# A change to a kernel

A Trainium2 kernel in raw Bass. Each change is traced through the code before it is run; then its result is given, and at the end why.

## The inputs

From the reference program:

~~~python
D_MODEL = 1024
BATCH = 1
SEQ = 512
DEPTH = 1
HEAD_DIM = 64
ATTN_GROUPS = ((128, 1), (512, 4), (2048, 16))
HEADS_PER_GROUP = 4
N_ATTN_HEADS = HEADS_PER_GROUP * len(ATTN_GROUPS)
ATTN_WIDTH = N_ATTN_HEADS * HEAD_DIM
BLK = 128
ROPE_THETA = 10000.0
SGU_CHUNK = 128
SGU_GROUPS = 12
SGU_GROUP_DIM = 64
SGU_WIDTH = SGU_GROUPS * SGU_GROUP_DIM
IN_WIDTH = 3 * ATTN_WIDTH + 2 * SGU_WIDTH + 2 * D_MODEL
SPLITS = (ATTN_WIDTH, 2 * ATTN_WIDTH, 3 * ATTN_WIDTH, 3 * ATTN_WIDTH + 2 * SGU_WIDTH, 3 * ATTN_WIDTH + 2 * SGU_WIDTH + D_MODEL)
N_EXPERTS = 32
TOP_K = 4
D_EXPERT = D_MODEL
SWIGLU_LIMIT = 7.0
SWIGLU_ALPHA = 1.702
MOE_BLOCK = 128
EPS = 1e-6
NEG_INF = -1e30
kernel_name = "hybrid_dilated_attn_sgu_moe"
_drawn_inputs = setup_inputs
def setup_inputs(seed: int = 0) -> dict:
    key = jax.random.key(seed)
    ks = jax.random.split(key, 20)
    f32 = jnp.float32
    nrm = lambda k, shape, scale: jax.random.normal(k, shape, f32) * scale
    x = jax.random.normal(ks[0], (BATCH, SEQ, D_MODEL), f32)
    offset = jax.random.randint(ks[1], (BATCH, 1), 0, 1024, dtype=jnp.int32)
    positions = offset + jnp.arange(SEQ, dtype=jnp.int32)[None, :]
    return {
        "x": x,
        "positions": positions,
        "norm1_g": 1.0 + nrm(ks[2], (DEPTH, D_MODEL), 0.02),
        "w_in": nrm(ks[3], (DEPTH, D_MODEL, IN_WIDTH), D_MODEL ** -0.5),
        "q_norm_g": 1.0 + nrm(ks[4], (DEPTH, HEAD_DIM), 0.02),
        "k_norm_g": 1.0 + nrm(ks[5], (DEPTH, HEAD_DIM), 0.02),
        "sgu_ln_g": 1.0 + nrm(ks[6], (DEPTH, SGU_WIDTH), 0.02),
        "sgu_ln_b": nrm(ks[7], (DEPTH, SGU_WIDTH), 0.02),
        "w_spatial": nrm(ks[8], (DEPTH, SGU_GROUPS, SGU_CHUNK, SGU_CHUNK), SGU_CHUNK ** -0.5),
        "b_spatial": 1.0 + nrm(ks[9], (DEPTH, SGU_GROUPS, SGU_CHUNK), 0.1),
        "w_branch_a": nrm(ks[10], (DEPTH, ATTN_WIDTH, D_MODEL), ATTN_WIDTH ** -0.5),
        "w_branch_b": nrm(ks[11], (DEPTH, SGU_WIDTH, D_MODEL), SGU_WIDTH ** -0.5),
        "w_out": nrm(ks[12], (DEPTH, D_MODEL, D_MODEL), D_MODEL ** -0.5),
        "norm2_g": 1.0 + nrm(ks[13], (DEPTH, D_MODEL), 0.02),
        "w_router": nrm(ks[14], (DEPTH, D_MODEL, N_EXPERTS), D_MODEL ** -0.5),
        "b_router": nrm(ks[15], (DEPTH, N_EXPERTS), 0.01),
        "w_gate_up": nrm(ks[16], (DEPTH, N_EXPERTS, D_MODEL, 2 * D_EXPERT), D_MODEL ** -0.5),
        "b_gate_up": nrm(ks[17], (DEPTH, N_EXPERTS, 2 * D_EXPERT), 0.01),
        "w_down": nrm(ks[18], (DEPTH, N_EXPERTS, D_EXPERT, D_MODEL), D_EXPERT ** -0.5),
        "b_down": nrm(ks[19], (DEPTH, N_EXPERTS, D_MODEL), 0.01),
    }
def setup_inputs(seed=0):
    import zlib
    import numpy as np
    out = dict(_drawn_inputs(seed))
    spreads = {}
    factors = {'q_norm_g': 5.157, 'k_norm_g': 7.281, 'b_gate_up': 8.0, 'b_down': 8.0, 'sgu_ln_b': 3.037}
    for name, (base, spread) in spreads.items():
        noise = np.random.default_rng([zlib.crc32(name.encode()), seed]).standard_normal(out[name].shape)
        drawn = base * np.exp(spread * noise) if base else spread * noise
        out[name] = __import__('jax').numpy.asarray(drawn.astype(out[name].dtype))
    for name, factor in factors.items():
        out[name] = (out[name] * factor).astype(out[name].dtype)
    return out
~~~

## The kernel

This version passes the check below. Parts that the changes do not touch are left out, as marked.

~~~python
from contextlib import ExitStack
import numpy as np
import concourse.bass as bass
from concourse import mybir
P = 128
F32 = mybir.dt.float32
I32 = mybir.dt.int32
U32 = mybir.dt.uint32
ALU = mybir.AluOpType
# ... lines 10 to 15 stand in the diff
class Steps:
    def __init__(self, eng, sem, before=0):
        self.eng, self.sem, self.before, self.n = eng, sem, before, 0
# ... lines 19 to 22 left out
def hybrid_layer(nc, x, positions, norm1_g, w_in, q_norm_g, k_norm_g, sgu_ln_g, sgu_ln_b, w_spatial,
                 b_spatial, w_branch_a, w_branch_b, w_out, norm2_g, w_router, b_router, w_gate_up,
                 b_gate_up, w_down, b_down, out):
    _, T, D = x.shape
    TT = T // P
    KD = D // P
    HD = q_norm_g.shape[1]
    HALF = HD // 2
    AW = w_branch_a.shape[1]
# ... lines 32 to 34 left out
    HPG = HEADS // GROUPS
    GW = HPG * HD
    SG = w_spatial.shape[1]
    SW = SG * HD
    E = w_router.shape[2]
    F = w_down.shape[2]
    KF = F // P
    TOPK = 4
    CW = 256
    PAIRS = D // CW
# ... lines 45 to 48 left out
    LIMIT, ALPHA = 7.0, 1.702
    COL_V = 3 * AW + SW
    COL_U = 3 * AW
    COL_GA = 3 * AW + 2 * SW
# ... lines 53 to 58 stand in the diff
        def sem(name):
            return ctx.enter_context(nc.semaphore(name))
        SLOT = 2 * F
        ring = sb("ring", [P, RING, SLOT])
        flat = ring[:, :, :].rearrange("p s n -> p (s n)")
        qk = flat[:, 0:2 * TT * AW].rearrange("p (k t n) -> p k t n", k=2, t=TT)
        at = 2 * TT * AW
# ... lines 66 to 78 left out
        work = sb("work", [P, 20480])
        o_x, o_h, o_qk, o_a, o_s = 0, 4096, 8192, 14336, 17408
        xs = work[:, o_x:o_x + TT * D].rearrange("p (t n) -> p t n", t=TT)
        hT = work[:, o_h:o_h + KD * T].rearrange("p (k t) -> p k t", k=KD)
        qkT = work[:, o_qk:o_qk + 12 * T].rearrange("p (k t) -> p k t", k=12)
        mergedT = work[:, o_qk:o_qk + KD * T].rearrange("p (k t) -> p k t", k=KD)
# ... lines 85 to 99 stand in the diff
        act = work[:, o_h + 3 * D:o_h + 4 * D].rearrange("p (k c) -> p k c", k=KF)
        sel = work[:, o_a + TT * D:o_a + TT * D + TT * P].rearrange("p (t c) -> p t c", t=TT)
        aux_at = o_a + TT * D + TT * P
        aux = work[:, aux_at:aux_at + TT * E * 2].rearrange("p (t e a) -> p t e a", t=TT, e=E)
        hot_at = aux_at + TT * E * 2
        hot = work[:, hot_at:hot_at + TT * TOPK * E].rearrange("p (t k e) -> p t k e", t=TT, k=TOPK)
        hotg_at = hot_at + TT * TOPK * E
        hotg = work[:, hotg_at:hotg_at + TT * TOPK * E].rearrange("p (t k e) -> p t k e", t=TT, k=TOPK)
        assert hotg_at + TT * TOPK * E <= 20480
# ... lines 109 to 115 stand in the diff
        wspT = sb("wspT", [P, SG, P])
        cos_t = sb("cos_t", [P, 8, HALF])
        sin_t = sb("sin_t", [P, 8, HALF])
# ... lines 119 to 125 stand in the diff
        bsp = sb("bsp", [P, SG])
        g1 = sb("g1", [P, KD])
        pos_i = sb("pos_i", [P, 8], I32)
# ... lines 129 to 133 left out
        mstat = sb("mstat", [P, 12, HPG])
        nmstat = sb("nmstat", [P, 12, HPG])
        lstat = sb("lstat", [P, 12, HPG])
# ... lines 137 to 143 stand in the diff
        idx = sb("idx", [P, 1], U32)
        scf = sc[:, :, :].rearrange("p a n -> p (a n)")
# ... lines 146 to 154 left out
        nblk = scf[:, 544:576]
        scan = scf[:, 576:576 + 96].rearrange("p (a n) -> p a n", a=2)
# ... lines 157 to 170 stand in the diff
        s_chunk = [sem(f"chunk_loaded{s}") for s in range(4)]
        consts = sem("consts_made")
# ... lines 173 to 191 left out
        out_done, out_read = sem("out_done"), sem("out_read")
# ... lines 193 to 198 left out
        s_slot = [sem(f"slot_loaded{s}") for s in range(RING)]
        slot_used = sem("slot_used")
# ... lines 201 to 208 stand in the diff
        pos = positions[0]
        smalls = [
            (pos_i[:, 0:4], pos.rearrange("(j p) -> p j", p=P)),
            (pos_i[:, 4:8], pos.rearrange("(p j) -> p j", p=P)),
            (g1[:, :], norm1_g[0].rearrange("(k p) -> p k", p=P)),
            (qkg[:, 0, :], q_norm_g[0].partition_broadcast(P)),
            (qkg[:, 1, :], k_norm_g[0].partition_broadcast(P)),
# ... lines 216 to 229 stand in the diff
            return [u % 4 - 1, u % 4] if 0 < u < 4 else [u % 4]
        def unit_width(u):
# ... lines 232 to 264 left out
        def _(sp):
            for t in range(TT):
                sp.dma_start(xs[:, t, :], x[0, t * P:(t + 1) * P, :]).then_inc(s_x, 16)
            last = {}
            for n in range(CHUNKS):
                w, c, k = chunk_src(n)
                s = chunk_slot(n)
                if s in last:
                    sp.wait_ge(*chunk_used(last[s]))
                last[s] = n
                sp.dma_start(stream[s][:, 0:k * CW].rearrange("p (k n) -> p k n", k=k),
# ... lines 276 to 281 stand in the diff
                if s < KD:
                    return ring[:, s, :], gate_up[s * P:(s + 1) * P, :]
# ... lines 284 to 286 left out
            for s in range(RING):
                if s >= KD:
# ... lines 289 to 295 stand in the diff
            items = sp.value_load(meta_i[0:1, 3 * MI:3 * MI + 1], min_val=E, max_val=E + 15)
            with sp.Fori(1, items) as i:
                e = sp.value_load(meta_i[0:1, bass.ds(i, 1)], min_val=0, max_val=E - 1)
                gu = w_gate_up[0, bass.ds(e, 1)].rearrange("e k n -> (e k) n")
# ... lines 300 to 306 stand in the diff
                        sp.wait_ge(slot_used, (i - 1) * (RING - 2) + s + 1 - (s > KD - 1))
                    sp.dma_start(*slot_copy(s, gu, dn)).then_inc(s_slot[s], 16)
            sp.wait_ge(y_added, items * 16)
            sp.dma_start(out[0], y_acc[0:T, :]).then_inc(out_stored, 16)
            sp.wait_ge(out_stored, 16)
        @block.gpsimd
        def _(pool):
            step = Steps(pool, pool_step)
            pool.sem_inc(rows_free, 1)
            pool.sem_inc(merged, 1)
            step(pool.memset(ident[:, :], 0.0))
            pool.affine_select(out=ident[:, :], in_=ident[:, :], compare_op=ALU.not_equal, fill=1.0, base=0,
                               pattern=[[-1, P]], channel_multiplier=1).then_inc(consts, 1)
            step(pool.memset(ones[:, :], 1.0))
            pool.affine_select(out=upper[:, :], in_=ones[:, :], compare_op=ALU.is_gt, fill=0.0, base=0,
                               pattern=[[1, P]], channel_multiplier=-1)
# ... lines 323 to 326 left out
            pool.affine_select(out=wsp_raw, in_=wsp_raw, compare_op=ALU.is_ge, fill=0.0, base=0,
                               pattern=[[0, SG], [-1, P]], channel_multiplier=1).then_inc(consts, 1)
            step(pool.memset(band[:, :], 0.0))
            step(pool.affine_select(out=band[:, :], in_=band[:, :], compare_op=ALU.is_ge, fill=NEG, base=P,
                                    pattern=[[-1, 2 * P]], channel_multiplier=1))
            step(pool.affine_select(out=band[:, :], in_=band[:, :], compare_op=ALU.is_ge, fill=NEG, base=0,
                                    pattern=[[1, 2 * P]], channel_multiplier=-1))
            pool.iota(dist, pattern=[[-1, P]], base=T, channel_multiplier=1)
            pool.iota(iota_e[:, :], pattern=[[1, E]], base=0, channel_multiplier=0,
# ... lines 336 to 341 stand in the diff
            pool.affine_select(out=pick[:, :, :].rearrange("p i (a d) -> p i a d", a=2),
                               in_=pick[:, :, :].rearrange("p i (a d) -> p i a d", a=2),
                               compare_op=ALU.is_equal, fill=0.0, base=0,
                               pattern=[[-1, 2], [-2, 2], [0, HD]], channel_multiplier=1).then_inc(consts, 1)
            for kind in range(2):
                for t in range(TT):
                    pool.wait_ge(scaled, kind * TT + t + 1)
                    v = qk[:, kind, t, :].rearrange("p (h d) -> p h d", d=HD)
                    pool.tensor_tensor(v, v, qkg[:, kind, :].unsqueeze(1).to_broadcast([P, HEADS, HD]),
                                       ALU.mult).then_inc(gained, 1)
            for t in range(TT):
                pool.wait_ge(ln_scaled, t + 1)
                step(pool.tensor_tensor(ztok[:, t, :], ztok[:, t, :], lnb[:, 0, :], ALU.mult))
                pool.tensor_tensor(ztok[:, t, :], ztok[:, t, :], lnb[:, 1, :], ALU.add).then_inc(ln_done, 1)
            with pool.Fori(0, PAIRS) as i:
                for jj in range(2):
                    pool.wait_ge(part_b, 2 * i + jj + 1)
                    m = mergedT[:, bass.ds(2 * i + jj, 1), :].rearrange("p a t -> p (a t)")
                    pool.tensor_tensor(m, m, pt[:, jj * T:jj * T + T], ALU.add).then_inc(merged, 1)
# ... lines 361 to 376 stand in the diff
        def _(ae):
            ae.sem_inc(yrow_ready, 1)
            for dst, src in smalls:
                ae.dma_start(dst, src, allow_slow_non_contiguous=True).then_inc(s_small, 16)
# ... lines 381 to 389 left out
            for b in range(SETUP):
                ae.wait_ge(setup_t, b + 1)
                src = bank[:, 4 + b % 4, :]
# ... lines 393 to 400 left out
            ae.sem_inc(proj_read, 2)
            for kind in range(3):
                for g in range(GROUPS):
                    for t in range(TT):
                        n = kind * 12 + g * TT + t
                        ae.wait_ge(proj_done, n + 1)
                        dst = (qk[:, kind] if kind < 2 else vtok)[:, t, g * GW:(g + 1) * GW]
                        ae.copy(dst, bank[:, n % 2, 0:CW]).then_inc(proj_read, 1)
# ... lines 409 to 424 left out
            for s in range(SLOTS):
# ... lines 426 to 429 left out
                if s < 24:
                    ae.wait_ge(proj_done, 36 + s + 1)
                    c, t = divmod(s, TT)
                    dst = ztok if c < 3 else utok
# ... lines 434 to 444 left out
            for a in range(2):
                for g in range(GROUPS):
                    ae.wait_ge(ml_t, 3 * a + g + 1)
                    src, dst = bank[0:HPG, 2 + 3 * a + g, :], mlrow[:, a, g, :]
                    if g > 0:
                        dst = dst.rearrange("p (m s) -> p s m", s=4)
                        src = src.rearrange("p (s m) -> p s m", s=4)
                    ae.copy(dst, src).then_inc(ml_e, 1)
            ae.wait_ge(gexp_in, 1)
            ae.activation(wrow, wrow, ACT.Exp, scale=SCALE).then_inc(gexp, 1)
            for k in range(KA):
                ae.wait_ge(sgu_t, k + 1)
                ae.copy(sguT[:, k, :], bank[:, 2 + k, :]).then_inc(sgu_e, 1)
            ae.sem_inc(gate_read, 4)
            with ae.Fori(0, PAIRS) as i:
                for ab in range(2):
                    for jj in range(2):
# ... lines 462 to 464 left out
                        ae.activation(sc[:, ab, jj * T:jj * T + T], bank[:, 4 * jj + ab, :],
                                      ACT.Sigmoid).then_inc(gate_read, 1)
            for t in range(TT):
                ae.wait_ge(out_read, 4 * (PAIRS - 1) + t + 1)
# ... lines 469 to 472 left out
            for t in range(TT):
                ae.wait_ge(hf_t, t + 1)
                b = 2 * (t % 2)
                ae.copy(hfT[:, :, t * P:(t + 1) * P].rearrange("p (a k) c -> p a k c", a=2),
# ... lines 477 to 482 stand in the diff
                        bank[:, 6 + half, :].rearrange("p (k c) -> p k c", k=4)).then_inc(gather_read, 1)
            ae.wait_ge(meta_loaded, 1)
            items = ae.value_load(meta_i[0:1, 3 * MI:3 * MI + 1], min_val=E, max_val=E + 15)
# ... lines 486 to 506 stand in the diff
            ve.wait_ge(consts, 4)
            step(ve.tensor_scalar(dist, dist, 3, None, ALU.bitwise_and))
# ... lines 509 to 511 left out
            ve.tensor_scalar(rs[:, :], ss[:, :], 1.0 / D, EPS, ALU.mult, ALU.add).then_inc(rms_var, 1)
            ve.wait_ge(rms_root, 1)
            step(ve.reciprocal(rs[:, :], rs[:, :]))
            for t in range(TT):
                ve.tensor_scalar(xr[:, t, :], xs[:, t, :], rs[:, t:t + 1], None, ALU.mult).then_inc(xr_ready, 1)
# ... lines 517 to 522 left out
            for which, dst in ((0, trig[:, 2]), (1, trig[:, 3])):
# ... lines 524 to 526 left out
                src = ang
                for part in TWO_PI:
                    step(ve.scalar_tensor_tensor(out=dst, in0=n_t, scalar=-part, in1=src, op0=ALU.mult, op1=ALU.add))
                    src = dst
                step(ve.tensor_scalar(dst, dst, 0.5 * float(np.pi) * which, PI_IN, ALU.add, ALU.min))
                step(ve.tensor_scalar(dst, dst, -PI_IN, None, ALU.max))
            ve.sem_inc(trig_ready, 1)
            for k in range(KD):
                ve.wait_ge(hT_t, k + 1)
                ve.tensor_scalar(hT[:, k, :], bank[:, k % 4, :], g1[:, k:k + 1], None, ALU.mult).then_inc(hT_e, 1)
# ... lines 537 to 610 left out
            for g in range(SG):
                ve.wait_ge(mix_done, g + 1)
                u_g = utok[:, :, g * HD:(g + 1) * HD]
                ve.scalar_tensor_tensor(out=u_g, in0=bank[:, g % 2, 0:TT * HD].rearrange("p (t d) -> p t d", t=TT),
                                        scalar=bsp[:, g:g + 1], in1=u_g, op0=ALU.add, op1=ALU.mult).then_inc(mix_read, 1)
# ... lines 616 to 619 left out
            ve.tensor_tensor(wrow, mr, mrow.unsqueeze(1).to_broadcast([HPG, GROUPS, T]), ALU.subtract).then_inc(gexp_in, 1)
# ... lines 621 to 625 left out
            ve.tensor_tensor(wrow, wrow, drow.unsqueeze(1).to_broadcast([HPG, GROUPS, T]), ALU.mult).then_inc(wrow_ready, 1)
            for k in range(KA):
                ve.wait_ge(spread_done, k + 1)
                ve.tensor_tensor(attnT[:, k, :], attnT[:, k, :], bank[:, 2 + k, :], ALU.mult).then_inc(spread_read, 1)
            ve.sem_inc(y_read, 4)
            with ve.Fori(0, PAIRS) as i:
                for ab in range(2):
                    for jj in range(2):
# ... lines 634 to 636 left out
                        if ab == 0:
                            dst = mergedT[:, bass.ds(2 * i + jj, 1), :].rearrange("p a t -> p (a t)")
                        else:
                            dst = pt[:, jj * T:jj * T + T]
# ... lines 641 to 644 left out
                        if ab == 1:
                            ve.wait_ge(y_read, n + 1 + 4)
                            ve.sem_inc(part_b, 1)
            for c in range(PAIRS):
                for t in range(TT):
# ... lines 650 to 652 left out
                    ve.tensor_tensor(v, v, bank[:, n % 2, 0:CW], ALU.add).then_inc(out_read, 1)
            ve.wait_ge(rms2_sum, TT)
            ve.tensor_scalar(rs[:, :], ss[:, :], 1.0 / D, EPS, ALU.mult, ALU.add).then_inc(rms2_var, 1)
            ve.wait_ge(rms2_root, 1)
            step(ve.reciprocal(rs[:, :], rs[:, :]))
            ve.wait_ge(s_g2, 16)
            for t in range(TT):
                ve.scalar_tensor_tensor(out=hf[:, t, :], in0=xs[:, t, :], scalar=rs[:, t:t + 1], in1=g2b,
                                        op0=ALU.mult, op1=ALU.mult).then_inc(hf_ready, 1)
            ve.wait_ge(logit_done, 1)
            step(ve.tensor_tensor(lg, bank[:, 4, 0:TT * E].rearrange("p (t e) -> p t e", t=TT),
# ... lines 664 to 675 left out
            ve.tensor_reduce(chosen, hot.rearrange("p t k e -> p t e k"), AX_X, ALU.add).then_inc(chosen_ready, 1)
            ve.wait_ge(topexp, 1)
            step(ve.tensor_reduce(gsum, ge, AX_X, ALU.add))
            step(ve.reciprocal(gsum, gsum))
# ... lines 680 to 686 stand in the diff
            ve.tensor_scalar(posm, posm, -1.0, None, ALU.add)
            step(ve.tensor_copy(cnt, bank[:, 5, TT * E:TT * E + E]))
# ... lines 689 to 704 left out
            step(ve.scalar_tensor_tensor(out=cmpn, in0=iota_e[:, :], scalar=meta[:, 0:1], in1=cnt,
                                         op0=ALU.is_equal, op1=ALU.mult))
# ... lines 707 to 774 stand in the diff
            for b in range(SETUP):
                if b >= 4:
                    pe.wait_ge(setup_e, b - 3)
                for a in range(4):
                    dst = bank[:, 4 + b % 4, :]
# ... lines 780 to 796 left out
            pe.wait_ge(setup_e, SETUP)
# ... lines 798 to 907 left out
            pe.wait_ge(merged, 2 * PAIRS + 1)
            pe.wait_ge(gate_read, 4 + 4 * PAIRS)
            for c in range(PAIRS):
                w = stream[c].rearrange("p (k n) -> p k n", k=KD)
                pe.wait_ge(s_chunk[c], 16 * chunk_turn[15 + 4 * PAIRS + c])
                for t in range(TT):
                    n = c * TT + t
                    if n >= 2:
                        pe.wait_ge(out_read, n - 1)
# ... lines 917 to 920 left out
            pe.wait_ge(out_read, 4 * PAIRS)
# ... lines 922 to 939 left out
                              start=(s == 0), stop=(s == t))
            for s in range(TT):
# ... lines 942 to 947 stand in the diff
            ins.then_inc(metarow_done, 1)
            pe.wait_ge(meta_loaded, 1)
            items = pe.value_load(meta_i[0:1, 3 * MI:3 * MI + 1], min_val=E, max_val=E + 15)
            def by_width(cls, work_at):
                with pe.If(cls < 1):
                    work_at(WIDTHS[0])
                with pe.Else():
                    with pe.If(cls < 2):
                        work_at(WIDTHS[1])
                    with pe.Else():
                        work_at(P)
# ... lines 959 to 970 left out
            def first_gather(N):
# ... lines 972 to 1021 stand in the diff
def kernel(**inputs):
# ... lines 1023 to 1035 left out
~~~

## The check

Each version is built for the chip and then run in the instruction-level simulator with its race detector on. The run must end, and the outputs must be finite and agree with the reference within bounds. A version can fail by a data race, a semaphore race, a deadlock, NaN or inf, wrong values, a read of memory that it has not written, or a refusal by the build. The simulator fills memory that was never written with NaN and refuses most reads of bytes that still belong to an earlier tile.

## Change 1, to the kernel above

~~~diff
--- before.py
+++ after.py
@@ -10,6 +10,7 @@
 ACT = mybir.ActivationFunctionType
 AX_X = mybir.AxisListType.X
 WIDTHS = (64, 96)
+HW = WIDTHS[0]
 ROUND = 1.5 * 2.0 ** 23
 PI_IN = 3.1415925
 TWO_PI = (6.28125, 0.0019354820251464844, -1.7484556025237907e-07)
@@ -53,6 +54,7 @@
     COL_GB = COL_GA + D
     assert T == 4 * P and GW == CW and SW == AW and D == F and KD == 8
     RING = KD + KF // 2
+    BW = D // 2
     with ExitStack() as ctx:
         def sb(name, shape, dt=F32):
             return ctx.enter_context(nc.sbuf_tensor(name, shape, dt))
@@ -85,15 +87,17 @@
         g2b = work[:, o_qk + KD * T:o_qk + KD * T + D]
         attnT = work[:, o_a:o_a + KA * T].rearrange("p (k t) -> p k t", k=KA)
         sguT = work[:, o_s:o_s + KA * T].rearrange("p (k t) -> p k t", k=KA)
-        bias_raw = work[0:E, o_qk:o_qk + 3 * F]
+        bias_raw = work[0:E, o_qk:o_qk + 2 * F]
+        bdn = work[0:E, o_qk + (KD * T) + D:o_qk + (KD * T) + 2 * D]
         wsp_raw = work[:, o_a:o_a + SG * P].rearrange("p (g s) -> p g s", g=SG)
         bsp_raw = work[0:SG, o_a + SG * P:o_a + SG * P + P]
         lnb = work[:, o_s:o_s + 2 * SW].rearrange("p (a n) -> p a n", a=2)
         hf = work[:, o_a:o_a + TT * D].rearrange("p (t n) -> p t n", t=TT)
         hfT = hT
         xgT = work[:, o_qk:o_qk + KD * P].rearrange("p (k c) -> p k c", k=KD)
-        yT = work[:, o_qk + D:o_qk + 2 * D].rearrange("p (k c) -> p k c", k=KD)
-        yrow = work[:, o_qk + 2 * D:o_qk + 3 * D]
+        yrow = work[:, o_qk + D:o_qk + 2 * D]
+        gu_tok = work[:, o_qk + 2 * D:o_qk + 4 * D].rearrange("p (b n) -> p b n", b=4)
+        bsum = work[:, o_h:o_h + TT * D].rearrange("p (t n) -> p t n", t=TT)
         gate = work[:, o_h:o_h + D].rearrange("p (k c) -> p k c", k=KF)
         up = work[:, o_h + D:o_h + 2 * D].rearrange("p (k c) -> p k c", k=KF)
         sg = work[:, o_h + 2 * D:o_h + 3 * D].rearrange("p (k c) -> p k c", k=KF)
@@ -109,7 +113,7 @@
         sc = sb("sc", [P, 2, 1024])
         pt = sb("pt", [P, 1024])
         dist = pt[:, 0:P].bitcast(I32)
-        slots_iota = pt[:, 0:T]
+        slots_iota, slots_twice = pt[:, 0:T], pt[:, T:T + P]
         ident = sb("ident", [P, P])
         upper = sb("upper", [P, P])
         ones = sb("ones", [P, P])
@@ -119,7 +123,7 @@
         band = sb("band", [P, 2 * P])
         diag = sb("diag", [P, P])
         qkg = sb("qkg", [P, 2, HD])
-        biases = sb("biases", [P, 3 * KF, E])
+        biases = sb("biases", [P, 2 * KF, E])
         wr = sb("wr", [P, KD, E])
         brb = sb("brb", [P, E])
         pick = sb("pick", [HPG, 2, P])
@@ -137,7 +141,7 @@
         bn = sb("bn", [P, TT, 2, 6])
         mv = sb("mv", [P, TT, 2])
         iota_e = sb("iota_e", [P, E])
-        pcol = sb("pcol", [P, 2])
+        pcol = sb("pcol", [P, 3])
         tiny = sb("tiny", [P, 16])
         MI = 64
         meta_i = cos_t[0:1, 0:4 * MI // HALF, :].rearrange("p a c -> p (a c)").bitcast(I32)
@@ -157,14 +161,18 @@
         cmpe = scf[:, 672:704]
         cmpn = scf[:, 704:736]
         meta = scf[:, 736:740]
-        bias_now = scf[:, 768:768 + 3 * KF]
+        bias_now = scf[:, 768:768 + 2 * KF]
         aux_now = scf[:, 800:800 + 2 * TT].rearrange("p (t a) -> p t a", t=TT)
         slot_now = scf[:, 810:812]
         slot_next = scf[:, 812:814]
         slot_pad = scf[:, 814:815]
         rel = scf[:, 816:820]
+        row_f = scf[:, 820:821]
+        gates = scf[:, 1024:1024 + TT * E].rearrange("p (t e) -> p t e", t=TT)
+        gatesT = scf[0:E, 1280:1280 + T]
         bank = ctx.enter_context(nc.psum_tensor("bank", [P, 8, 512], F32))
         y_acc = nc.dram_tensor("y_acc", [T + P, D], F32, kind="Internal").ap()
+        y_halves = y_acc.rearrange("t (h n) -> (t h) n", h=2)
         s_x, s_small, s_g2 = sem("x_loaded"), sem("small_loaded"), sem("g2_loaded")
         psum_clear, trig_ready, trig_done = sem("psum_clear"), sem("trig_ready"), sem("trig_done")
         consts2, ln_scaled = sem("moe_consts_made"), sem("ln_scaled")
@@ -201,8 +209,11 @@
         sel_ready, gather_done, gather_read = sem("sel_ready"), sem("gather_done"), sem("gather_read")
         gu_done, gated, sig_done, act_ready, up_read = (
             sem("gate_up_done"), sem("gate_ready"), sem("sigmoid_done"), sem("act_ready"), sem("gu_read"))
-        down_done, yT_ready, rows_done, yrow_ready, y_added = (
-            sem("down_done"), sem("yT_ready"), sem("rows_done"), sem("yrow_ready"), sem("y_added"))
+        down_done, yrow_ready, y_added = sem("down_done"), sem("yrow_ready"), sem("y_added")
+        gu_out_a, gu_out_b, gu_t = sem("gate_up_out_a"), sem("gate_up_out_b"), sem("gate_up_transposed")
+        gates_ready, gatesT_t, gatesT_e, bsum_done, bsum_read, bias_added = (
+            sem("gates_ready"), sem("gatesT_transposed"), sem("gatesT_evacuated"), sem("bias_sum_done"),
+            sem("bias_sum_read"), sem("bias_added"))
         slot_idx, slot_idx_read, now_ready = sem("slot_idx_done"), sem("slot_idx_read"), sem("slot_now_ready")
         out_stored, add_turn, rows_free = sem("out_stored"), sem("add_turn"), sem("rows_free")
         block = ctx.enter_context(nc.Block())
@@ -216,14 +227,13 @@
             (wsp_raw, w_spatial[0].rearrange("g t s -> t g s")),
             (bsp_raw, b_spatial[0]),
             (bias_raw[:, 0:2 * F], b_gate_up[0]),
-            (bias_raw[:, 2 * F:3 * F], b_down[0]),
             (wr[:, :, :], w_router[0].rearrange("(k p) e -> p k e", p=P)),
             (brb[:, :], b_router[0].partition_broadcast(P)),
             (lnb[:, 0, :], sgu_ln_g[0].partition_broadcast(P)),
             (lnb[:, 1, :], sgu_ln_b[0].partition_broadcast(P)),
         ]
         SMALL = len(smalls)
-        SETUP = SG // 4 + 1 + 3 * KF // 4
+        SETUP = SG // 4 + 1 + 2 * KF // 4
         CONSTS = 5
         SLOTS = 31
         def unit_blocks(u):
@@ -276,6 +286,7 @@
                              w[0].rearrange("(k p) n -> p k n", p=P)[:, :, c:c + CW]).then_inc(s_chunk[s], 16)
             sp.wait_ge(o_read, 12)
             sp.dma_start(g2b, norm2_g[0].partition_broadcast(P)).then_inc(s_g2, 16)
+            sp.dma_start(bdn, b_down[0]).then_inc(s_g2, 16)
             sp.wait_ge(sgu_t, KA)
             sp.wait_ge(spread_done, KA)
             def slot_copy(s, gate_up, down):
@@ -289,7 +300,7 @@
                     sp.wait_ge(*chunk_used(CHUNKS - 4 + s - KD))
                 sp.dma_start(*slot_copy(s, w_gate_up[0, 0], w_down[0, 0])).then_inc(s_slot[s], 16)
             for t in range(TT):
-                sp.wait_ge(out_read, 4 * (PAIRS - 1) + t + 1)
+                sp.wait_ge(bias_added, t + 1)
                 sp.dma_start(y_acc[t * P:(t + 1) * P, :], xs[:, t, :]).then_inc(x1_stored, 16)
             sp.dma_start(y_acc[T:T + P, :], xs[:, 0, :]).then_inc(x1_stored, 16)
             sp.wait_ge(meta_loaded, 1)
@@ -300,7 +311,7 @@
                 dn = w_down[0, bass.ds(e, 1)].rearrange("e k n -> (e k) n")
                 for s in range(RING):
                     if s == KD - 1:
-                        sp.wait_ge(gu_done, i * 4)
+                        sp.wait_ge(gu_done, i * 2)
                     elif s == RING - 1:
                         sp.wait_ge(down_done, i)
                     else:
@@ -336,6 +347,9 @@
                       allow_small_or_imprecise_dtypes=True)
             pool.iota(pcol[:, 0:1], pattern=[[1, 1]], base=0, channel_multiplier=1,
                       allow_small_or_imprecise_dtypes=True)
+            step(pool.memset(pcol[:, 2:3], 1.0))
+            pool.affine_select(out=pcol[:, 2:3], in_=pcol[:, 2:3], compare_op=ALU.is_ge, fill=0.0, base=-HW,
+                               pattern=[[0, 1]], channel_multiplier=1)
             pool.iota(pcol[:, 1:2], pattern=[[1, 1]], base=T + 1, channel_multiplier=1,
                       allow_small_or_imprecise_dtypes=True).then_inc(consts, 1)
             step(pool.memset(pick[:, :, :], 1.0))
@@ -361,16 +375,26 @@
             pool.wait_ge(out_done, 1)
             pool.iota(slots_iota, pattern=[[1, T]], base=0, channel_multiplier=0,
                       allow_small_or_imprecise_dtypes=True)
+            pool.iota(slots_twice, pattern=[[0, 2], [1, HW]], base=0, channel_multiplier=0,
+                      allow_small_or_imprecise_dtypes=True)
             pool.iota(aux[:, :, :, 0], pattern=[[P, TT], [0, E]], base=1, channel_multiplier=1,
                       allow_small_or_imprecise_dtypes=True).then_inc(consts2, 1)
+            for t in range(TT):
+                pool.wait_ge(bsum_read, t + 1)
+                pool.tensor_tensor(xs[:, t, :], xs[:, t, :], bsum[:, t, :], ALU.add).then_inc(bias_added, 1)
             pool.wait_ge(meta_loaded, 1)
             items = pool.value_load(meta_i[0:1, 3 * MI:3 * MI + 1], min_val=E, max_val=E + 15)
             with pool.Fori(0, items) as i:
                 pool.wait_ge(yrow_ready, i + 2)
                 pool.wait_ge(x1_stored, 16 * (TT + 1))
                 pool.sem_inc(add_turn, 1)
-                pool.indirect_dma_start(y_acc, bass.IndirectOffsetOnAxis(ap=idx[:, 0:1], axis=0), yrow, None,
-                                        compute_op=ALU.add).then_inc(y_added, 16)
+                cls = pool.value_load(meta_i[0:1, bass.ds(i + 2 * MI, 1)], min_val=0, max_val=2)
+                with pool.If(cls < 1):
+                    pool.indirect_dma_start(y_halves, bass.IndirectOffsetOnAxis(ap=idx[:, 0:1], axis=0),
+                                            yrow[:, 0:BW], None, compute_op=ALU.add).then_inc(y_added, 16)
+                with pool.Else():
+                    pool.indirect_dma_start(y_acc, bass.IndirectOffsetOnAxis(ap=idx[:, 0:1], axis=0), yrow, None,
+                                            compute_op=ALU.add).then_inc(y_added, 16)
                 pool.wait_ge(y_added, i * 16 + 16)
                 pool.sem_inc(rows_free, 1)
         @block.scalar
@@ -477,6 +501,12 @@
                         bank[:, b:b + 2, :].rearrange("p a (k c) -> p a k c", k=4)).then_inc(hf_e, 1)
             ae.wait_ge(topd, 1)
             ae.activation(ge, ge, ACT.Exp).then_inc(topexp, 1)
+            ae.wait_ge(gatesT_t, 1)
+            ae.copy(gatesT, bank[0:E, 7, :]).then_inc(gatesT_e, 1)
+            for t in range(TT):
+                ae.wait_ge(bsum_done, t + 1)
+                b = 2 * (t % 2)
+                ae.copy(bsum[:, t, :], bank[:, b:b + 2, :].rearrange("p a n -> p (a n)")).then_inc(bsum_read, 1)
             def read_gather(half, n):
                 ae.wait_ge(gather_done, n)
                 ae.copy(xgT[:, 4 * half:4 * half + 4, :],
@@ -486,21 +516,32 @@
             read_gather(0, 1)
             read_gather(1, 2)
             with ae.Fori(0, items) as i:
+                cls = ae.value_load(meta_i[0:1, bass.ds(i + 2 * MI, 1)], min_val=0, max_val=2)
+                def sigmoids(N):
+                    for h in range(2):
+                        ae.wait_ge(gated, 2 * i + h + 1)
+                        ae.activation(sg[:, 4 * h:4 * h + 4, 0:N], gate[:, 4 * h:4 * h + 4, 0:N], ACT.Sigmoid,
+                                      scale=ALPHA).then_inc(sig_done, 1)
                 for h in range(2):
-                    ae.wait_ge(gated, 2 * i + h + 1)
-                    ae.activation(sg[:, 4 * h:4 * h + 4, :], gate[:, 4 * h:4 * h + 4, :], ACT.Sigmoid,
-                                  scale=ALPHA).then_inc(sig_done, 1)
+                    ae.wait_ge(gu_done, 2 * i + h + 1)
+                    ae.copy(gu_tok[:, h, :], bank[:, h, :]).then_inc(gu_out_a, 1)
+                with ae.If(cls < 1):
+                    sigmoids(HW)
+                with ae.Else():
+                    sigmoids(P)
                 for h in range(2):
                     read_gather(h, 2 * i + h + 3)
-                ae.wait_ge(rows_done, i + 2)
+                ae.wait_ge(down_done, i + 1)
                 ae.wait_ge(now_ready, i + 1)
                 ae.wait_ge(rows_free, i + 1)
-                ae.activation(yrow, bank[:, 4:6, :].rearrange("p a n -> p (a n)"), ACT.Copy,
-                              scale=slot_now[:, 1:2]).then_inc(yrow_ready, 1)
+                with ae.If(cls < 1):
+                    ae.activation(yrow[:, 0:BW], bank[:, 4, :], ACT.Copy, scale=slot_now[:, 1:2]).then_inc(yrow_ready, 1)
+                with ae.Else():
+                    ae.activation(yrow, bank[:, 4:6, :].rearrange("p a n -> p (a n)"), ACT.Copy,
+                                  scale=slot_now[:, 1:2]).then_inc(yrow_ready, 1)
         @block.vector
         def _(ve):
             step = Steps(ve, dve_step)
-            ve.sem_inc(yT_ready, 1)
             for b in range(8):
                 ins = ve.memset(bank[:, b, :], 0.0)
             ins.then_inc(psum_clear, 1)
@@ -680,7 +721,9 @@
             step(ve.tensor_tensor(ge, ge, gsum.unsqueeze(2).to_broadcast([P, TT, TOPK]), ALU.mult))
             step(ve.tensor_tensor(hotg, hot, ge.unsqueeze(3).to_broadcast([P, TT, TOPK, E]), ALU.mult))
             ve.wait_ge(consts2, 1)
-            step(ve.tensor_reduce(aux[:, :, :, 1], hotg.rearrange("p t k e -> p t e k"), AX_X, ALU.add))
+            ve.tensor_reduce(gates, hotg.rearrange("p t k e -> p t e k"), AX_X, ALU.add).then_inc(gates_ready, 1)
+            ve.wait_ge(gates_ready, 1)
+            step(ve.tensor_copy(aux[:, :, :, 1], gates))
             ve.wait_ge(place_done, 1)
             places = bank[:, 5, 0:TT * E].rearrange("p (t e) -> p t e", t=TT)
             step(ve.scalar_tensor_tensor(out=posm, in0=places, scalar=1.0, in1=chosen, op0=ALU.add, op1=ALU.mult))
@@ -707,68 +750,84 @@
             step(ve.tensor_reduce(tiny[:, 2:3], cmpn, AX_X, ALU.add))
             step(ve.scalar_tensor_tensor(out=tiny[:, 3:4], in0=meta[:, 1:2], scalar=-float(P), in1=tiny[:, 2:3],
                                          op0=ALU.mult, op1=ALU.add))
-            step(ve.tensor_scalar(tiny[:, 4:5], tiny[:, 3:4], float(WIDTHS[0]), None, ALU.is_gt))
+            step(ve.tensor_scalar(tiny[:, 5:6], meta[:, 1:2], 0.0, None, ALU.is_gt))
+            step(ve.scalar_tensor_tensor(out=tiny[:, 4:5], in0=tiny[:, 3:4], scalar=float(WIDTHS[0]), in1=tiny[:, 5:6],
+                                         op0=ALU.is_gt, op1=ALU.max))
             step(ve.scalar_tensor_tensor(out=meta[:, 2:3], in0=tiny[:, 3:4], scalar=float(WIDTHS[1]), in1=tiny[:, 4:5],
                                          op0=ALU.is_gt, op1=ALU.add))
+            step(ve.tensor_scalar(tiny[:, 6:7], tiny[:, 4:5], -float(T), float(T), ALU.mult, ALU.add))
+            step(ve.scalar_tensor_tensor(out=meta[:, 1:2], in0=meta[:, 1:2], scalar=float(P), in1=tiny[:, 6:7],
+                                         op0=ALU.mult, op1=ALU.add))
             ve.tensor_copy(meta[:, 3:4], ends[:, E - 1:E]).then_inc(meta_ready, 1)
             ve.wait_ge(metarow_done, 1)
             ve.tensor_copy(meta_i, bank[0:1, 6, 0:4 * MI]).then_inc(meta_loaded, 1)
             ve.wait_ge(meta_loaded, 1)
             items = ve.value_load(meta_i[0:1, 3 * MI:3 * MI + 1], min_val=E, max_val=E + 15)
-            def select(e, b):
+            def select(e, at):
                 ve.tensor_copy(aux_now, aux[:, :, bass.ds(e, 1), :].rearrange("p t e a -> p t (e a)"))
                 step_v(ve.tensor_copy(rel, posm[:, :, bass.ds(e, 1)].rearrange("p t e -> p (t e)")))
                 for t in range(TT):
-                    ins = ve.tensor_scalar(sel[:, t, :], slots_iota[:, bass.ds(b * P, P)], rel[:, t:t + 1], None,
+                    ins = ve.tensor_scalar(sel[:, t, :], pt[:, bass.ds(at, P)], rel[:, t:t + 1], None,
                                            ALU.is_equal)
                 ins.then_inc(sel_ready, 1)
             step_v = Steps(ve, dve_moe)
-            select(0, 0)
-            MOE_STEPS = 11
+            at0 = ve.value_load(meta_i[0:1, MI:MI + 1], min_val=0, max_val=T)
+            select(0, at0)
+            MOE_STEPS = 12
             ve.wait_ge(slot_idx, 1)
             ve.tensor_copy(slot_next, bank[:, 0, 0:2]).then_inc(slot_idx_read, 1)
+            ve.wait_ge(bias_added, TT)
             with ve.Fori(0, items) as i:
                 step_v = Steps(ve, dve_moe, i * MOE_STEPS + 1)
                 e = ve.value_load(meta_i[0:1, bass.ds(i, 1)], min_val=0, max_val=E - 1)
-                ve.wait_ge(yT_ready, i + 1)
+                cls = ve.value_load(meta_i[0:1, bass.ds(i + 2 * MI, 1)], min_val=0, max_val=2)
                 step_v(ve.tensor_copy(bias_now, biases[:, :, bass.ds(e, 1)].rearrange("p j e -> p (j e)")))
                 e1 = ve.value_load(meta_i[0:1, bass.ds(i + 1, 1)], min_val=0, max_val=E - 1)
-                b1 = ve.value_load(meta_i[0:1, bass.ds(i + 1 + MI, 1)], min_val=0, max_val=3)
+                at1 = ve.value_load(meta_i[0:1, bass.ds(i + 1 + MI, 1)], min_val=0, max_val=T)
                 ve.wait_ge(slot_idx, i + 1)
-                select(e1, b1)
+                select(e1, at1)
                 ve.wait_ge(rows_free, i + 1)
                 ve.wait_ge(yrow_ready, i + 1)
                 ve.wait_ge(slot_idx_read, i + 1)
                 ve.tensor_copy(slot_now, slot_next)
                 step_v(ve.tensor_scalar(slot_pad, slot_next[:, 0:1], 0.0, pcol[:, 1:2], ALU.is_equal, ALU.mult))
-                ve.scalar_tensor_tensor(out=idx[:, :], in0=slot_next[:, 0:1], scalar=-1.0, in1=slot_pad,
-                                        op0=ALU.add, op1=ALU.add).then_inc(now_ready, 1)
-                for h in range(2):
+                step_v(ve.scalar_tensor_tensor(out=row_f, in0=slot_next[:, 0:1], scalar=-1.0, in1=slot_pad,
+                                               op0=ALU.add, op1=ALU.add))
+                def swiglu(h, N, g_in, u_in):
                     lo, hi = 4 * h, 4 * h + 4
-                    bg = bias_now[:, lo:hi].unsqueeze(2).to_broadcast([P, 4, P])
-                    bu = bias_now[:, KF + lo:KF + hi].unsqueeze(2).to_broadcast([P, 4, P])
-                    g_h, u_h, s_h, a_h = gate[:, lo:hi, :], up[:, lo:hi, :], sg[:, lo:hi, :], act[:, lo:hi, :]
-                    ve.wait_ge(gu_done, 4 * i + 2 * h + 1)
-                    step_v(ve.tensor_tensor(g_h, bank[:, h, :].rearrange("p (k c) -> p k c", k=4), bg, ALU.add))
+                    bg = bias_now[:, lo:hi].unsqueeze(2).to_broadcast([P, 4, N])
+                    bu = bias_now[:, KF + lo:KF + hi].unsqueeze(2).to_broadcast([P, 4, N])
+                    g_h, u_h, s_h, a_h = (v[:, lo:hi, 0:N] for v in (gate, up, sg, act))
+                    ve.wait_ge(gu_t, 2 * i + h + 1)
+                    step_v(ve.tensor_tensor(g_h, g_in, bg, ALU.add))
                     ve.tensor_scalar(g_h, g_h, LIMIT, None, ALU.min).then_inc(gated, 1)
-                    ve.wait_ge(gu_done, 4 * i + 2 * h + 2)
-                    step_v(ve.tensor_tensor(u_h, bank[:, 2 + h, :].rearrange("p (k c) -> p k c", k=4), bu, ALU.add))
+                    step_v(ve.tensor_tensor(u_h, u_in, bu, ALU.add))
                     step_v(ve.tensor_scalar(u_h, u_h, LIMIT, -LIMIT, ALU.min, ALU.max))
                     step_v(ve.scalar_tensor_tensor(out=u_h, in0=u_h, scalar=1.0, in1=g_h, op0=ALU.add, op1=ALU.mult))
                     ve.wait_ge(sig_done, 2 * i + h + 1)
                     ve.tensor_tensor(a_h, u_h, s_h, ALU.mult).then_inc(act_ready, 1)
-                ve.wait_ge(down_done, i + 1)
-                ve.wait_ge(rows_done, i + 1)
-                ve.tensor_tensor(yT.rearrange("p (a k) c -> p a k c", a=2),
-                                 bank[:, 4:6, :].rearrange("p a (k c) -> p a k c", k=4),
-                                 bias_now[:, 2 * KF:3 * KF].rearrange("p (a k) -> p a k", a=2).unsqueeze(3)
-                                 .to_broadcast([P, 2, 4, P]), ALU.add).then_inc(yT_ready, 1)
+                with ve.If(cls < 1):
+                    ve.scalar_tensor_tensor(out=idx[:, :], in0=row_f, scalar=2.0, in1=pcol[:, 2:3],
+                                            op0=ALU.mult, op1=ALU.add).then_inc(now_ready, 1)
+                    ve.sem_inc(gu_out_b, 2)
+                    n_steps = step_v.n
+                    for h in range(2):
+                        both = bank[:, 2 + h, :].rearrange("p (k a c) -> p k a c", k=4, a=2)
+                        swiglu(h, HW, both[:, :, 0, :], both[:, :, 1, :])
+                with ve.Else():
+                    step_v.n = n_steps
+                    ve.tensor_copy(idx[:, :], row_f).then_inc(now_ready, 1)
+                    for h in range(2):
+                        ve.wait_ge(gu_done, 2 * i + h + 1)
+                        ve.tensor_copy(gu_tok[:, 2 + h, :], bank[:, 2 + h, :]).then_inc(gu_out_b, 1)
+                    for h in range(2):
+                        swiglu(h, P, bank[:, h, :].rearrange("p (k c) -> p k c", k=4),
+                               bank[:, 2 + h, :].rearrange("p (k c) -> p k c", k=4))
                 ve.wait_ge(slot_idx, i + 2)
                 ve.tensor_copy(slot_next, bank[:, 0, 0:2]).then_inc(slot_idx_read, 1)
                 assert step_v.n == MOE_STEPS, step_v.n
         @block.tensor
         def _(pe):
-            pe.sem_inc(rows_done, 1)
             pe.wait_ge(psum_clear, 1)
             pe.wait_ge(consts, 3)
             pe.wait_ge(s_small, 16 * SMALL)
@@ -942,6 +1001,19 @@
                 ins = pe.matmul(bank[:, 5, TT * E:TT * E + E], ones[:, :], chosen[:, s, :],
                                 start=(s == 0), stop=(s == TT - 1))
             ins.then_inc(place_done, 1)
+            pe.wait_ge(gates_ready, 1)
+            pe.wait_ge(s_g2, 32)
+            for t in range(TT):
+                ins = pe.transpose(bank[0:E, 7, t * P:(t + 1) * P], gates[:, t, :], ident[:, :])
+            ins.then_inc(gatesT_t, 1)
+            pe.wait_ge(gatesT_e, 1)
+            for t in range(TT):
+                if t >= 2:
+                    pe.wait_ge(bsum_read, t - 1)
+                for b in range(2):
+                    ins = pe.matmul(bank[:, 2 * (t % 2) + b, :], gatesT[:, t * P:(t + 1) * P], bdn[:, b * BW:(b + 1) * BW],
+                                    start=True, stop=True)
+                ins.then_inc(bsum_done, 1)
             pe.wait_ge(meta_ready, 1)
             for c in range(4):
                 ins = pe.matmul(bank[0:1, 6, c * MI:(c + 1) * MI], meta[:, c:c + 1], ident[:, 0:MI], start=True, stop=True)
@@ -972,50 +1044,68 @@
                 gather(0, N)
                 gather(1, N)
             by_width(cls0, first_gather)
+            pe.wait_ge(bsum_read, TT)
             slots_of()
             with pe.Fori(0, items) as i:
                 cls = pe.value_load(meta_i[0:1, bass.ds(i + 2 * MI, 1)], min_val=0, max_val=2)
                 cls1 = pe.value_load(meta_i[0:1, bass.ds(i + 1 + 2 * MI, 1)], min_val=0, max_val=2)
                 pe.wait_ge(gather_read, 2 * i + 2)
                 pe.wait_ge(slot_idx_read, i + 1)
-                def gate_up(N):
+                def gate_up(halves):
                     for k in range(KD):
                         pe.wait_ge(s_slot[k], 16 * (i + 1))
-                        for b in (0, 2, 1, 3):
-                            for f in range(4):
-                                ins = pe.matmul(bank[:, b, f * P:f * P + N],
-                                                ring[:, k, (4 * b + f) * P:(4 * b + f + 1) * P], xgT[:, k, 0:N],
-                                                start=(k == 0 and f == 0), stop=(k == KD - 1), skip_group_check=True)
+                        for h in range(2):
+                            for a in range(2):
+                                out_ap, x_k = ((bank[a * HW:(a + 1) * HW, h, :], xgT[:, k, 0:HW]) if halves else
+                                               (bank[:, 2 * a + h, :], xgT[:, k, :]))
+                                at = a * F + h * BW
+                                ins = pe.matmul(out_ap, x_k, ring[:, k, at:at + BW], start=(k == 0), stop=(k == KD - 1))
                             if k == KD - 1:
                                 ins.then_inc(gu_done, 1)
                         if k < KD - 1:
                             ins.then_inc(slot_used, 1)
-                by_width(cls, gate_up)
+                def transpose_gu(halves):
+                    for h in range(2):
+                        pe.wait_ge(gu_out_a, 2 * i + h + 1)
+                        pe.wait_ge(gu_out_b, 2 * i + h + 1)
+                        for j in range(4):
+                            f = slice(j * P, (j + 1) * P)
+                            if halves:
+                                ins = pe.transpose(bank[:, 2 + h, f], gu_tok[:, h, f], ident[:, :])
+                            else:
+                                pe.transpose(bank[:, h, f], gu_tok[:, h, f], ident[:, :])
+                                ins = pe.transpose(bank[:, 2 + h, f], gu_tok[:, 2 + h, f], ident[:, :])
+                        ins.then_inc(gu_t, 1)
+                with pe.If(cls < 1):
+                    gate_up(True)
+                    transpose_gu(True)
+                with pe.Else():
+                    gate_up(False)
+                    transpose_gu(False)
                 pe.wait_ge(sel_ready, i + 2)
                 by_width(cls1, lambda N: gather(0, N))
                 pe.wait_ge(yrow_ready, i + 1)
-                def down(N):
+                def down(halves):
                     for j in range(KF):
                         s = KD + j // 2
                         if j % 2 == 0:
                             pe.wait_ge(s_slot[s], 16 * (i + 1))
                         if j % 4 == 0:
                             pe.wait_ge(act_ready, 2 * i + j // 4 + 1)
-                        for d in range(KD):
-                            at = (j % 2) * D + d * P
-                            ins = pe.matmul(bank[:, 4 + d // 4, (d % 4) * P:(d % 4) * P + N], ring[:, s, at:at + P],
-                                            act[:, j, 0:N], start=(j == 0 and d % 4 == 0), stop=(j == KF - 1),
-                                            skip_group_check=True)
+                        for b in range(2):
+                            out_ap, a_j = ((bank[b * HW:(b + 1) * HW, 4, :], act[:, j, 0:HW]) if halves else
+                                           (bank[:, 4 + b, :], act[:, j, :]))
+                            at = (j % 2) * D + b * BW
+                            ins = pe.matmul(out_ap, a_j, ring[:, s, at:at + BW], start=(j == 0), stop=(j == KF - 1))
                         if j % 2 == 1 and j < KF - 1:
                             ins.then_inc(slot_used, 1)
                     ins.then_inc(down_done, 1)
-                by_width(cls, down)
+                with pe.If(cls < 1):
+                    down(True)
+                with pe.Else():
+                    down(False)
                 by_width(cls1, lambda N: gather(1, N))
                 slots_of()
-                pe.wait_ge(yT_ready, i + 2)
-                for d in range(KD):
-                    ins = pe.transpose(bank[:, 4 + d // 4, (d % 4) * P:(d % 4 + 1) * P], yT[:, d, :], ident[:, :])
-                ins.then_inc(rows_done, 1)
 _INS = ["x", "positions", "norm1_g", "w_in", "q_norm_g", "k_norm_g", "sgu_ln_g", "sgu_ln_b", "w_spatial", "b_spatial",
         "w_branch_a", "w_branch_b", "w_out", "norm2_g", "w_router", "b_router", "w_gate_up", "b_gate_up", "w_down",
         "b_down"]
~~~

### Trace

1. The diff in order.
- `HW` = 64 and `BW` = 512 are new. `bias_raw` shrinks to 2F, and `bdn` sits at work 13312..14336.
- `yrow` moves to 9216..10240, `gu_tok` takes 10240..12288, and `bsum` takes 4096..8192.
- `slots_twice` is pt 512..640. `biases` shrinks, and `pcol` gains column 2. `row_f`, `gates`, `gatesT` and `y_halves` are new.
- Semaphores: `rows_done` and `yT_ready` go. `gu_out_a/b`, `gu_t`, `gates_ready`, `gatesT_t/e`, `bsum_done/read` and `bias_added` come.
- SP: a `bdn` load is added on `s_g2`, the store waits on `bias_added`, and `gu_done` counts 2 per item.
- Pool: new constants (the `slots_twice` iota, and a memset and affine_select for `pcol` column 2), the bias add into `xs`, and an If around the indirect add.
- ACT: `gatesT`, `bsum` and `gu_tok` copies, with sigmoid and yrow split by class.
- Vector: `gates`, changed meta columns, `select` by offset, a 12-step body, and `swiglu` by class.
- PE: gates transpose, bias matmuls in banks 0..3, token-major gate/up, transposes back, token-major down.

2. Overlay of `work`. The `mergedT` view covers 8192..12288, `g2b` 12288..13312, `bdn` 13312..14336, and `o_a` begins at 14336. So `bdn` meets neither `g2b` nor `hf`. It lies in the old `qkT`, and both loads follow `sp.wait_ge(o_read, 12)`, the wait already used to overwrite other `qkT` blocks. `xgT`, `yrow` and `gu_tok` end at 12288. No overlap shows.

3. Does `bsum` destroy a live `hfT`? The ACT copy waits on `bsum_done`, behind `gatesT_e` and `gates_ready`, which vector raises after the top-k results. Those come from the logits that read `hfT`. Later `gate`, `up`, `sg` and `act` reuse the bytes; vector has `ve.wait_ge(bias_added, TT)` before its loop, and ACT writes `sg` only after `gated`. Closed.

4. Bias pass on PE. t=0 writes banks 0,1; t=1 writes banks 2,3; t=2 waits `bsum_read` 1; t=3 waits 2. Pool adds row t after `bsum_read` t+1, and SP stores after `bias_added` t+1. The last store of `xs[:, 0, :]` follows all four. `gatesT` is copied out of bank 7 before PE passes `gatesT_e`, so `gather(1)` cannot meet that read. The first `slots_of()` follows `bsum_read` 4.

5. Meta values. With b=0 and 50 rows left: tiny5=0, tiny4=0, class 0, tiny6=512, at=512, which is `slots_twice`. With b=0 and 80 rows: tiny4=1, class 1, at=0. With b=1 and 20 rows: tiny4=1, class 1, at=128. With 110 rows: class 2. `meta[:, 1:2]` is rewritten after its other readers. The slice at 512 ends at 640, inside `pt`.

6. Destination rows in the half class. Slots p and p+64 pick the same token. `down(True)` puts columns 0..511 on partitions 0..63 of bank 4 and 512..1023 on 64..127. The index is 2*row + (p>=64), matching `y_halves`. An empty slot gives row T+p, so at most 2*639+1 = 1279 of 1280 rows, and no two partitions share an index. That answers the duplicate-index warning for accumulating scatters.

7. Zero regions. In half mode, gate writes quadrants 0,1 and up quadrants 2,3 of bank h, each with `start=(k == 0)`. The Trainium skill's PSUM page makes `first_mm` clear bits per bank and written quadrant, so the two groups stay apart. Full mode uses banks 2a+h, one group each.

8. Counts. `gu_done` rises on the a=1 matmul of each h at k=7: 2 per item. SP at i=1 waits 2, and at i=5 waits 10. `gu_out_b` gains 2 in either branch, `gu_out_a` 2, `gu_t` 2. Vector steps are bias, rel, slot_pad, row_f and 2*4 in `swiglu`, giving 12; `step_v.n = n_steps` restarts the Else branch at 4. The assertion holds.

9. Loop reuse. In full mode the transposes overwrite banks 0..3 only after both copies are counted. A later `gu_tok` write waits for a `gu_done` that PE raises after the earlier transposes. `down` waits `yrow_ready` i+1 before reusing bank 4, and `act_ready` 2i+2 puts vector's bank reads before `slots_of()`. `yrow` writes wait `rows_free`. No cycle appears: PE transposes need only the copies, and the copies need only `gu_done`.

10. The second load on `s_g2`. SP issues:
`sp.dma_start(g2b, norm2_g[0].partition_broadcast(P)).then_inc(s_g2, 16)`
`sp.dma_start(bdn, b_down[0]).then_inc(s_g2, 16)`
with no wait between them. PE waits `s_g2` for 32, the full total. Vector still has the unchanged `ve.wait_ge(s_g2, 16)` before reading `g2b`. Which load supplies that 16?

11. Before the change only the `g2b` load could. Now the total is 32, and 16 can be `bdn` alone or part of each. The Trainium skill's DMA page says completion is not FIFO per issuing engine, and that two DMAs in flight sharing one semaphore can pass a wait meant for the first. `bdn` covers 32 partitions and `g2b` 128, so the smaller may well land first.

12. Could another wait order `g2b` before vector's read? SP never waits on `s_g2` itself. PE's wait for 32 lies behind `gates_ready`, which vector raises after its `hf` multiply. The nearest vector waits ahead of that read, `rms2_sum` and `rms2_root`, concern ACT's sums over `xs` and the root in `rs`, not `g2b`. The printed path offers no completion edge for `g2b`. Elapsed time probably makes the values right, yet it is not an order.

13. Forecast. Addressing, counts, bank reuse and branch balance close. What remains is a partial-count wait on a semaphore that two unordered loads increment. It exists in program structure on every schedule, and the race detector should report it at vector's `s_g2` wait, ahead of a data race on `g2b`. A semaphore race is expected.

Verdict before the run: it fails with a semaphore race (chance of passing: 13 in 100).

### Result

The version failed with a semaphore race.

~~~text
SemaphoreRace: DVE (I-1516) waits for semaphore $102 g2_loaded >= 16, which can be met by SP (I-123) (incremented it to 16) and also by SP (I-124) (incremented it to 32): on hardware the wait may pass after either.
~~~

## Trying a fix

Steps 10 to 12 found this fault. DVE (I-1516) is the vector `ve.wait_ge(s_g2, 16)` on $102 `g2_loaded`; SP (I-123) and (I-124) are the `g2b` and `bdn` loads, counting 16 and 32. The vector wait must count both loads, as PE's does.

~~~diff
--- before.py
+++ after.py
@@ -697,5 +697,5 @@
             ve.wait_ge(rms2_root, 1)
             step(ve.reciprocal(rs[:, :], rs[:, :]))
-            ve.wait_ge(s_g2, 16)
+            ve.wait_ge(s_g2, 32)
             for t in range(TT):
                 ve.scalar_tensor_tensor(out=hf[:, t, :], in0=xs[:, t, :], scalar=rs[:, t:t + 1], in1=g2b,
~~~

At 32 both loads must have landed, so no partial count can satisfy the vector wait, and `g2b` is ordered before the `hf` multiply. Both loads are issued after the same `o_read` wait, without depending on vector's later work, so no cycle arises. No semaphore or space is added. The remaining risk is a second fault hidden in the class branches, the bias pass or the left-out lines; the trace's counts speak against one, so a pass is expected. Chance of passing: 77 in 100.

The patched version passed the check.

The run confirms that waiting for the full count satisfies the check; the patched version was not run on a chip. The patch cures the fault, with more order than `hf` needs: vector now waits for `bdn`, which it never reads. "The vector wait must count both loads" is too strong: a separate semaphore for `bdn`, with the waits adapted, would also separate the counts.

## Why change 1 failed

An increment that a wait does not count is safe when it is ordered after the wait, or after the increments that the wait counted; here the `bdn` load's was ordered after neither. Before the change `g2b` was the only load shown on `s_g2`, so 16 was its full count.

A chip would be exposed too: `hf` could be computed from stale `g2b` bytes. How often that would happen was not measured.

The trace in hindsight. The forecast before the run was right, and steps 10 to 12 decided it. One clause of step 9 is too strong: "the copies need only `gu_done`" is true of ACT's copies, while vector's copies and its `ve.sem_inc(gu_out_b, 2)` also stand behind its waits on `slot_idx`, `rows_free`, `yrow_ready` and `slot_idx_read`. Those waits concern earlier work, so the forecast is not affected. Step 11's remark that the smaller load may land first is a guess and was not needed. Step 9 also leans on the left-out body of `slots_of`. The patched version differs from the failing one in the vector wait alone, so its pass shows that no other edit was needed for this check.

To carry over. When a change adds a DMA to an existing semaphore, list every wait on that semaphore in all engines. A wait that the new load can overlap must ask for the full total of the loads, not the count that sufficed for the first load alone; otherwise the new load must be ordered after that wait or after the increments that it counts, or needs a semaphore of its own.
